# A change to a kernel

A Trainium2 kernel in Tile for eight cores. Each change is traced through the code before it is run; then its result is given, and at the end why.

## The reference

~~~python
import jax, jax.numpy as jnp
from jax import lax
import numpy as np
D_MODEL = 1024
BATCH = 1
SEQ = 256
DEPTH = 4
N_MIXERS = 3
N_A = (DEPTH + 2) // 3
N_B = (DEPTH + 1) // 3
N_C = DEPTH // 3
D_RNN = 1280
A_HEADS = 16
A_HEAD_DIM = D_RNN // A_HEADS
A_CONV = 4
LRU_C = 8.0
D_SGU = D_MODEL
SGU_CHUNK = 128
SGU_GROUPS = 8
SGU_GROUP_DIM = D_SGU // SGU_GROUPS
D_CONV = D_MODEL
C_CONV = 3
D_FF = 4 * D_MODEL
EPS = 1e-6
kernel_name = "hybrid_rglru_sgu_shortconv_trunk"
def _rmsnorm(x, g):
    x32 = x.astype(jnp.float32)
    y = x32 * lax.rsqrt(jnp.mean(x32 * x32, axis=-1, keepdims=True) + EPS)
    return y.astype(x.dtype) * g
def _causal_dwconv(x, w):
    k = w.shape[0]
    return lax.conv_general_dilated(
        x, w[:, None, :].astype(x.dtype), window_strides=(1,),
        padding=[(k - 1, 0)], dimension_numbers=("NWC", "WIO", "NWC"),
        feature_group_count=x.shape[-1])
def _lru_combine(left, right):
    a_l, b_l = left
    a_r, b_r = right
    return a_l * a_r, a_r * b_l + b_r
def _rglru_mixer(h, w_in, conv_w, conv_b, gate_a_w, gate_a_b, gate_x_w, gate_x_b, lam, w_out):
    b, s, _ = h.shape
    gate, xr = jnp.split(h @ w_in, 2, axis=-1)
    gate = jax.nn.gelu(gate)
    xr = _causal_dwconv(xr, conv_w) + conv_b
    xh = xr.reshape(b, s, A_HEADS, A_HEAD_DIM)
    r = jax.nn.sigmoid(jnp.einsum("bshi,hij->bshj", xh, gate_a_w).reshape(b, s, D_RNN) + gate_a_b)
    ig = jax.nn.sigmoid(jnp.einsum("bshi,hij->bshj", xh, gate_x_w).reshape(b, s, D_RNN) + gate_x_b)
    log_a = -LRU_C * r.astype(jnp.float32) * jax.nn.softplus(-lam.astype(jnp.float32))
    a = jnp.exp(log_a)
    u = jnp.sqrt(-jnp.expm1(2.0 * log_a)) * (ig * xr).astype(jnp.float32)
    _, hs = lax.associative_scan(_lru_combine, (a, u), axis=1)
    return (hs.astype(h.dtype) * gate) @ w_out
def _sgu_mixer(h, w_in, norm_g, w_s, s_bias, w_out):
    b, s, _ = h.shape
    z = jax.nn.gelu(h @ w_in)
    u, v = jnp.split(z, 2, axis=-1)
    v = _rmsnorm(v, norm_g)
    n_chunks = s // SGU_CHUNK
    v = v.reshape(b, n_chunks, SGU_CHUNK, SGU_GROUPS, SGU_GROUP_DIM)
    causal = jnp.tril(jnp.ones((SGU_CHUNK, SGU_CHUNK), dtype=bool))
    w_causal = jnp.where(causal[None], w_s, jnp.zeros((), w_s.dtype))
    mixed = jnp.einsum("gts,bnsgc->bntgc", w_causal, v) + s_bias.T[None, None, :, :, None]
    y = u * mixed.reshape(b, s, D_SGU)
    return y @ w_out
def _shortconv_mixer(h, w_in, conv_w, w_out):
    gb, gc, xv = jnp.split(h @ w_in, 3, axis=-1)
    y = gb * _causal_dwconv(gc * xv, conv_w)
    return y @ w_out
def _sqrelu_mlp(h, w1, w2):
    return jnp.square(jax.nn.relu(h @ w1)) @ w2
def setup_float32(seed: int = 0) -> dict:
    key = jax.random.key(0)
    ks = jax.random.split(key, 24)
    f32 = jnp.float32
    def w(k, shape, fan_in):
        return jax.random.normal(k, shape, f32) * (fan_in ** -0.5)
    def gain(k, shape):
        return 1.0 + 0.1 * jax.random.normal(k, shape, f32)
    def bias(k, shape, scale=0.1):
        return scale * jax.random.normal(k, shape, f32)
    a_c = jax.random.uniform(ks[11], (N_A, D_RNN), f32, minval=0.9, maxval=0.999)
    a0 = a_c ** (1.0 / LRU_C)
    a_lambda = jnp.log(a0) - jnp.log1p(-a0)
    return {
        "x": jax.random.normal(ks[0], (BATCH, SEQ, D_MODEL), f32),
        "norm_mix_g": gain(ks[1], (DEPTH, D_MODEL)),
        "norm_mlp_g": gain(ks[2], (DEPTH, D_MODEL)),
        "final_norm_g": gain(ks[3], (D_MODEL,)),
        "a_w_in": w(ks[4], (N_A, D_MODEL, 2 * D_RNN), D_MODEL),
        "a_conv_w": w(ks[5], (N_A, A_CONV, D_RNN), A_CONV),
        "a_conv_b": bias(ks[6], (N_A, D_RNN)),
        "a_gate_a_w": w(ks[7], (N_A, A_HEADS, A_HEAD_DIM, A_HEAD_DIM), A_HEAD_DIM),
        "a_gate_a_b": bias(ks[8], (N_A, D_RNN)),
        "a_gate_x_w": w(ks[9], (N_A, A_HEADS, A_HEAD_DIM, A_HEAD_DIM), A_HEAD_DIM),
        "a_gate_x_b": bias(ks[10], (N_A, D_RNN)),
        "a_lambda": a_lambda,
        "a_w_out": w(ks[12], (N_A, D_RNN, D_MODEL), D_RNN),
        "b_w_in": w(ks[13], (N_B, D_MODEL, 2 * D_SGU), D_MODEL),
        "b_norm_g": gain(ks[14], (N_B, D_SGU)),
        "b_w_s": w(ks[15], (N_B, SGU_GROUPS, SGU_CHUNK, SGU_CHUNK), SGU_CHUNK),
        "b_s_bias": gain(ks[16], (N_B, SGU_GROUPS, SGU_CHUNK)),
        "b_w_out": w(ks[17], (N_B, D_SGU, D_MODEL), D_SGU),
        "c_w_in": w(ks[18], (N_C, D_MODEL, 3 * D_CONV), D_MODEL),
        "c_conv_w": w(ks[19], (N_C, C_CONV, D_CONV), C_CONV),
        "c_w_out": w(ks[20], (N_C, D_CONV, D_MODEL), D_CONV),
        "mlp_w1": w(ks[21], (DEPTH, D_MODEL, D_FF), D_MODEL),
        "mlp_w2": w(ks[22], (DEPTH, D_FF, D_MODEL), D_FF),
    }
def reference_float32(x, norm_mix_g, norm_mlp_g, final_norm_g,
              a_w_in, a_conv_w, a_conv_b, a_gate_a_w, a_gate_a_b, a_gate_x_w, a_gate_x_b, a_lambda, a_w_out,
              b_w_in, b_norm_g, b_w_s, b_s_bias, b_w_out,
              c_w_in, c_conv_w, c_w_out,
              mlp_w1, mlp_w2):
    for i in range(DEPTH):
        kind, j = i % N_MIXERS, i // N_MIXERS
        h = _rmsnorm(x, norm_mix_g[i])
        if kind == 0:
            mix = _rglru_mixer(h, a_w_in[j], a_conv_w[j], a_conv_b[j], a_gate_a_w[j], a_gate_a_b[j],
                               a_gate_x_w[j], a_gate_x_b[j], a_lambda[j], a_w_out[j])
        elif kind == 1:
            mix = _sgu_mixer(h, b_w_in[j], b_norm_g[j], b_w_s[j], b_s_bias[j], b_w_out[j])
        else:
            mix = _shortconv_mixer(h, c_w_in[j], c_conv_w[j], c_w_out[j])
        x = x + mix
        x = x + _sqrelu_mlp(_rmsnorm(x, norm_mlp_g[i]), mlp_w1[i], mlp_w2[i])
    return _rmsnorm(x, final_norm_g)
_drawn_inputs = setup_float32
def setup_float32(seed=0):
    import zlib
    import numpy as np
    out = dict(_drawn_inputs(seed))
    spreads = {}
    factors = {'a_gate_a_b': 4.762}
    for name, (base, spread) in spreads.items():
        noise = np.random.default_rng([zlib.crc32(name.encode()), seed]).standard_normal(out[name].shape)
        drawn = base * np.exp(spread * noise) if base else spread * noise
        out[name] = __import__('jax').numpy.asarray(drawn.astype(out[name].dtype))
    for name, factor in factors.items():
        out[name] = (out[name] * factor).astype(out[name].dtype)
    return out
def setup_inputs():
    return {k: jnp.asarray(v).astype(jnp.bfloat16) for k, v in setup_float32(0).items()}
def reference(**inputs):
    out = reference_float32(**{k: v.astype(jnp.float32) for k, v in inputs.items()})
    return jax.tree.map(lambda v: v.astype(jnp.bfloat16), out)
~~~

## The kernel

This version passes the check below.

~~~python
import concourse.bass as bass
import concourse.tile as tile
from concourse import mybir
BF = mybir.dt.bfloat16
F32 = mybir.dt.float32
ALU = mybir.AluOpType
AF = mybir.ActivationFunctionType
GROUPS = [list(range(8))]
EPS = 1e-6
D = 1024
C0 = 0.7978845608028654
C1 = 0.044715 * C0
MESH = ("core_a", "core_b", "hbm")
def input_shard_spec():
    return {
        "a_conv_w": (None, None, MESH),
        "a_conv_b": (None, MESH),
        "a_gate_a_w": (None, MESH, None, None),
        "a_gate_a_b": (None, MESH),
        "a_gate_x_w": (None, MESH, None, None),
        "a_gate_x_b": (None, MESH),
        "a_lambda": (None, MESH),
        "a_w_out": (None, MESH, None),
        "b_norm_g": (None, MESH),
        "b_w_s": (None, MESH, None, None),
        "b_s_bias": (None, MESH, None),
        "b_w_out": (None, MESH, None),
        "c_conv_w": (None, None, MESH),
        "c_w_out": (None, MESH, None),
        "mlp_w1": (None, None, MESH),
        "mlp_w2": (None, MESH, None),
    }
class Trunk:
    def __init__(self, tc, ins, outs):
        self.tc, self.nc, self.ins, self.out = tc, tc.nc, ins, outs[0]
    def build(self, const, wts, work, xps, zps, ops):
        self.const, self.wts, self.work = const, wts, work
        self.xps, self.zps, self.ops = xps, zps, ops
        self.recv = [[const.tile([128, D], BF, name=f"recv{s}{h}") for h in range(2)] for s in range(4)] * 2
        self.gath = [[const.tile([128, 8, 128], BF, name=f"gath{s}{h}") for h in range(2)] for s in range(4)] * 2
        self.rbc = {s: [const.tile([128, 8, 16], F32, name=f"rbc{s}{h}") for h in range(2)] for s in (2, 4, 6)}
        self.vst = [const.tile([128, 8], F32, name=f"vst{h}") for h in range(2)]
        shared = [t[:] for row in self.recv[:4] + self.gath[:4] + list(self.rbc.values()) for t in row]
        shared += [t[:] for t in self.vst]
        n_sems = 16 + 16 + 6 + 2
        ET = mybir.EngineType
        order = [ET.PE, ET.DVE, ET.Activation, ET.Pool, ET.SP]
        with self.tc.collective(replica_groups=GROUPS, shared_outs=shared, sems=n_sems) as cc:
            self.cc, self.sem_i = cc, 0
            with self.tc.manual_schedule(engines=set(order)):
                self.start()
                self.run()
    def run(self):
        def adv(g, n=1):
            for _ in range(n):
                next(g, None)
        def mix(*turns):
            for g, n in zip(turns[::2], turns[1::2]):
                adv(g, n)
        def unit(g, prev):
            adv(g, 2)
            adv(prev, 2)
            adv(g)
            adv(prev)
            adv(g, 99)
        a0, a1 = [self.mixer_a(0, 0, h) for h in range(2)]
        adv(a0)
        self.first_rb(0)
        self.params_a()
        mix(a0, 2, a1, 1)
        self.first_rb(1)
        self.params_lam()
        mix(a0, 1, a1, 1, a0, 2, a1, 1)
        self.late_loads()
        adv(a1)
        self.late_gains()
        self.warm(8)
        mix(a0, 1, a1, 1, a0, 2, a1, 1, a0, 1, a1, 2, a0, 99)
        o = self.own(0, 0, "M")
        self.warm(5)
        mix(a1, 2, o, 2, a1, 99, o, 1)
        self.warm(2)
        o, m = self.own(0, 1, "M"), self.mlp(1, 0, 0)
        mix(m, 1, o, 2, m, 2, o, 1)
        self.late_constants()
        adv(m, 99)
        unit(self.mlp(1, 0, 1), self.own(1, 0, "B"))
        b0, b1 = [self.mixer_b(2, h) for h in range(2)]
        o = self.own(1, 1, "B")
        mix(b0, 2, o, 2)
        self.warm(4)
        mix(b0, 2, o, 1, b1, 1)
        self.late_diags()
        mix(b0, 1, b1, 1, b0, 1)
        self.warm(1)
        mix(b1, 2, b0, 99)
        o = self.own(2, 0, "M")
        self.warm(4)
        mix(b1, 1, o, 2, b1, 1)
        self.warm(2)
        mix(o, 1, b1, 99)
        unit(self.mlp(3, 1, 0), self.own(2, 1, "M"))
        unit(self.mlp(3, 1, 1), self.own(3, 0, "C"))
        unit(self.mixer_c(4, 0), self.own(3, 1, "C"))
        unit(self.mixer_c(4, 1), self.own(4, 0, "M"))
        unit(self.mlp(5, 2, 0), self.own(4, 1, "M"))
        unit(self.mlp(5, 2, 1), self.own(5, 0, "A"))
        a0, a1 = [self.mixer_a(6, 1, h) for h in range(2)]
        o = self.own(5, 1, "A")
        mix(a0, 3, o, 1, a0, 1, o, 2, a0, 2, a1, 2, a0, 1, a1, 2)
        self.warm(8)
        mix(a0, 2, a1, 1, a0, 1, a1, 3, a0, 99)
        self.warm(5)
        o = self.own(6, 0, "M")
        mix(a1, 2, o, 2, a1, 99, o, 1)
        self.warm(2)
        unit(self.mlp(7, 3, 0), self.own(6, 1, "M"))
        o = self.finish(0)
        unit(self.mlp(7, 3, 1), o)
        adv(o, 99)
        adv(self.finish(1), 99)
    def send(self, dst, src, **pat):
        cc = self.cc
        sem = cc.sems[self.sem_i]
        self.sem_i += 1
        inc = cc.remote_dma_broadcast_einops(dst, src, remote_sem=sem, **pat)
        cc.wait_inc(sem, inc, acquire=[dst])
    def slices(self, name, l, n, width, parts, step):
        t = self.wts.tile([128, 8, len(parts), width], BF, name=name + str(l))
        out = []
        for part in parts:
            src = self.ins[n][l][:, bass.ds(self.pid * width + part * step, width)].rearrange("(k p) c -> p k c", p=128)
            for k in range(0, 8, 4):
                out.append((t[:, k:k + 4, parts.index(part), :], src[:, k:k + 4, :]))
        return t, out
    def rows(self, name, src, n, p, cut=1):
        t = self.wts.tile([p, n, src.shape[-1]], BF, name=name)
        v = src.rearrange("(k p) c -> p k c", p=p)
        return t, [(t[:, k:k + cut, :], v[:, k:k + cut, :]) for k in range(0, n, cut)]
    def weights(self):
        ins = self.ins
        self.pid = self.nc.sync.partition_id()
        self.w_a_in, self.w_a_out, self.w1, self.w2 = [], [], [], []
        loads = {}
        for l in range(2):
            t, p = self.slices("wain", l, "a_w_in", 160, (1, 0), 1280)
            self.w_a_in.append(t)
            t, q = self.rows(f"waout{l}", ins["a_w_out"][l], 2, 80)
            self.w_a_out.append(t)
            loads["A%d" % l] = p + q
        for l in range(4):
            t, p = self.rows(f"w1{l}", ins["mlp_w1"][l], 8, 128)
            self.w1.append(t)
            t, q = self.rows(f"w2{l}", ins["mlp_w2"][l], 4, 128)
            self.w2.append(t)
            q = [(d[:, :, n * 512:n * 512 + 512], v[:, :, n * 512:n * 512 + 512]) for d, v in q for n in range(2)]
            loads["M%d" % l] = p + q
        self.w_b_in, p = self.slices("wbin", 0, "b_w_in", 128, (0, 1), 1024)
        self.w_b_out, q = self.rows("wbout", ins["b_w_out"][0], 1, 128)
        loads["B"] = p + q
        self.w_c_in, p = self.slices("wcin", 0, "c_w_in", 128, (1, 2, 0), 1024)
        self.w_c_out, q = self.rows("wcout", ins["c_w_out"][0], 1, 128)
        loads["C"] = p + q
        return loads
    def load(self, pieces):
        for dst, src in pieces:
            self.nc.sync.dma_start(out=dst, in_=src)
    def load_more(self, n):
        part, self.later = self.later[:n], self.later[n:]
        if part:
            d = part[0][0]
            self.nc.gpsimd.memset(d[0:1, 0:1] if len(d.shape) == 2 else d[0:1, 0:1, 0:1], 0.0)
            self.load(part)
    def start(self):
        nc, ins, C, work = self.nc, self.ins, self.const, self.work
        x = ins["x"][0]
        loads = self.weights()
        self.later = loads["M1"][8:] + loads["C"] + loads["M2"] + loads["A1"] + loads["M3"]
        nc.scalar.preload_act_table_set("natural_log_exp_and_others")
        x_in = []
        p1 = C.tile([32, 128], BF, name="par1")
        p2 = [C.tile([16, 80], BF, name="par2"), C.tile([8, 80], BF, name="par2b")]
        self.par8 = C.tile([80, 24], F32, name="par8T")
        self.dg = C.tile([80, 2, 8, 80], BF, name="dga")
        p3 = C.tile([44, 128], BF, name="par3")
        self.gw = C.tile([81, 2, 2, 2, 80], BF, name="gatew")
        for h in range(2):
            t = C.tile([128, D], BF, name=f"xin{h}")
            nc.scalar.dma_start(out=t[:], in_=x[h * 128:(h + 1) * 128, :])
            x_in.append(t)
            if h == 0:
                nc.scalar.dma_start(out=p1[:], in_=ins["norm_mix_g"].rearrange("l (b p) -> (l b) p", p=128))
        self.load(loads["A0"][0:2])
        x_own = C.tile([16, 2, D], BF, name="xown")
        self.load(loads["A0"][2:])
        for h in range(2):
            nc.sync.dma_start(out=x_own[:, h, :], in_=x[bass.ds(self.pid * 16 + h * 128, 16), :])
        self.load(loads["M0"])
        self.load(loads["B"])
        self.load(loads["M1"][:8])
        idf = C.tile([128, 128], F32, name="identf")
        nc.gpsimd.memset(idf[:], 1.0)
        nc.gpsimd.affine_select(out=idf[:], in_=idf[:], pattern=[[-1, 128]], compare_op=ALU.is_equal, fill=0.0, base=0, channel_multiplier=1)
        nc.gpsimd.dma_start(out=p2[0][:], in_=ins["a_conv_w"].rearrange("l t (h p) -> (l t h) p", p=80))
        nc.gpsimd.dma_start(out=p2[1][0:4, :], in_=ins["a_conv_b"].rearrange("l (h p) -> (l h) p", p=80))
        nc.gpsimd.dma_start(out=p2[1][4:8, :], in_=ins["a_lambda"].rearrange("l (h p) -> (l h) p", p=80))
        self.load_gates(0)
        ws_in = C.tile([128, 128], BF, name="wsin")
        sb_row = C.tile([1, 128], BF, name="sbrow")
        self.late_in = (p3, ws_in, sb_row)
        V = nc.vector
        zeros = C.tile([128, 128], BF, name="zerosb")
        V.memset(zeros[:], 0.0)
        self.zeros = C.tile([128, 512], BF, name="zeros5")
        V.memset(self.zeros[:], 0.0)
        self.spare = self.xps.tile([128, 512], F32, name="spare")
        self.warm(5)
        self.onesm = C.tile([128, 128], BF, name="onesm")
        V.memset(self.onesm[:], 1.0 / D)
        self.ones1 = C.tile([128, 128], F32, name="ones1")
        V.memset(self.ones1[:], 1.0)
        self.onesb = C.tile([1, 128], BF, name="onesb")
        V.memset(self.onesb[:], 1.0)
        self.eps = C.tile([128, 1], F32, name="epst")
        V.memset(self.eps[:], EPS)
        self.ln2 = C.tile([128, 1], F32, name="ln2t")
        V.memset(self.ln2[:], 0.6931471805599453)
        self.tiny = C.tile([128, 1], F32, name="tinyt")
        V.memset(self.tiny[:], 1e-37)
        self.xr = [C.tile([80, 2, 260], BF, name=f"xr{l}") for l in range(2)]
        self.hs = [C.tile([80, 2, 256], F32, name=f"hs{l}") for l in range(2)]
        self.pc = C.tile([128, 258], BF, name="pc")
        for t in self.xr:
            V.memset(t[:, :, 0:3], 0.0)
        V.memset(self.pc[:, 0:2], 0.0)
        self.xc = [C.tile([81, 2, 128], BF, name=f"xc{h}") for h in range(2)]
        for t in self.xc:
            V.memset(t[:], 1.0)
        idb = C.tile([128, 128], BF, name="identb")
        V.tensor_copy(idb[:], idf[:])
        self.idf, self.idb = idf, idb
        self.sel = C.tile([128, 16], F32, name="self32")
        V.tensor_reduce(out=self.sel[:], in_=idf[:].rearrange("p (r t) -> p t r", r=8), axis=mybir.AxisListType.X, op=ALU.add)
        self.selb = C.tile([128, 16], BF, name="selb")
        V.tensor_copy(self.selb[:], self.sel[:])
        self.sel_cur = [self.selb, self.selb]
        self.p2 = p2
        ps = self.zps.tile([128, 128], F32, name="z")
        nc.tensor.matmul(ps[:, 0:32], p1[:], idb[0:32, 0:32], start=True, stop=True)
        self.warm(1)
        self.g_mix = C.tile([128, 32], F32, name="gmix")
        V.tensor_copy(self.g_mix[:], ps[:, 0:32])
        self.h_cur, self.rb_cur, rstd = [], [], []
        for h in range(2):
            ms = C.tile([128, 1], F32, name=f"ms{h}")
            nc.scalar.activation(self.w1[3][:, 0:2, :], x_in[h][:].rearrange("p (a b) -> p a b", a=2), AF.Square, scale=1.0 / 32.0, accum_out=ms[:])
            self.rsqrt(ms[:], ms[:])
            rstd.append(ms)
        for h in range(2):
            hT = work.tile([128, D], BF, name="snd")[:].rearrange("p (b t) -> p b t", b=8)
            for n in range(2):
                ps = self.ops.tile([128, 4, 128], F32, name="o")
                for j in range(4):
                    b = n * 4 + j
                    nc.tensor.matmul(ps[:, j, :], x_in[h][:, b * 128:(b + 1) * 128], idb[:], start=True, stop=True)
                V.tensor_tensor(out=hT[:, n * 4:n * 4 + 4, :], in0=ps[:], in1=self.g_mix[:, n * 4:n * 4 + 4].unsqueeze(2).to_broadcast([128, 4, 128]), op=ALU.mult)
            self.h_cur.append(hT)
            self.warm(2 - h)
        self.rstd0 = rstd
        self.params_taps()
        self.load_gains()
        xp = self.xps.tile([128, 2, 8, 16], F32, name="xp")
        self.xp = [xp[:, h] for h in range(2)]
        nc.tensor.matmul(xp[:], zeros[:], self.zeros[:, 0:256], start=True, stop=True)
        self.xp_init = x_own
    def params_taps(self):
        nc, idb = self.nc, self.idb
        ps = self.zps.tile([128, 128], F32, name="z")
        nc.tensor.matmul(ps[0:80, 0:16], self.p2[0][:], idb[0:16, 0:16], start=True, stop=True)
        nc.scalar.activation(self.par8[:, 0:16], ps[0:80, 0:16], AF.Copy)
        self.diag_a(nc.gpsimd, 0)
    def params_a(self):
        nc, idb = self.nc, self.idb
        ps = self.zps.tile([128, 128], F32, name="z")
        nc.tensor.matmul(ps[0:80, 0:8], self.p2[1][:], idb[0:8, 0:8], start=True, stop=True)
        nc.scalar.activation(self.par8[:, 16:24], ps[0:80, 0:8], AF.Copy)
    def params_lam(self):
        nc, C, V = self.nc, self.const, self.nc.vector
        lam = self.par8[:, 20:24]
        t = C.tile([80, 4], F32, name="lamt")
        t2 = C.tile([80, 4], F32, name="lamt2")
        nc.scalar.activation(t[:], lam, AF.Abs)
        nc.scalar.activation(t[:], t[:], AF.Exp, scale=-1.0)
        nc.scalar.activation(t[:], t[:], AF.Ln, bias=self.ones1[0:80, 0:1])
        V.tensor_scalar(out=t2[:], in0=lam, scalar1=-1.0, scalar2=0.0, op0=ALU.mult, op1=ALU.max)
        V.tensor_tensor(out=t[:], in0=t[:], in1=t2[:], op=ALU.add)
        V.tensor_scalar(out=t[:], in0=t[:], scalar1=16.0, scalar2=1e-37, op0=ALU.mult, op1=ALU.max)
        self.lnc = C.tile([80, 4], F32, name="lnc")
        nc.scalar.activation(self.lnc[:], t[:], AF.Ln)
    def first_rb(self, h):
        ps = self.zps.tile([128, 128], F32, name="z")
        self.nc.tensor.matmul(ps[:], self.rstd0[h][:].to_broadcast([128, 128]), self.idf[:], start=True, stop=True)
        rb = self.work.tile([128, 8, 16], F32, name="rb0")
        self.nc.vector.tensor_copy(rb[:].rearrange("p r t -> p (r t)"), ps[:])
        self.rb_cur.append(rb)
    def load_gates(self, l):
        q = self.nc.gpsimd
        for g, nm in enumerate(("a", "x")):
            q.dma_start(out=self.gw[0:80, l, g, :, :], in_=self.ins[f"a_gate_{nm}_w"][l].rearrange("h i j -> i h j"))
            q.dma_start(out=self.gw[80:81, l, g, :, :], in_=self.ins[f"a_gate_{nm}_b"][l:l + 1].rearrange("o (h j) -> o h j", h=2))
    def init_xp(self, h):
        nc = self.nc
        x_own = self.xp_init
        for b in range(8):
            nc.tensor.matmul(self.xp[h][:, b, :], x_own[:, h, b * 128:(b + 1) * 128], self.idb[0:16, 0:16], start=False, stop=True, skip_group_check=True)
    def warm(self, n):
        for _ in range(n):
            self.nc.tensor.matmul(self.spare[:], self.zeros[:, 0:128], self.zeros[:], start=True, stop=True)
    def diag_a(self, eng, l):
        eng.tensor_tensor(
            out=self.dg[:, l], in0=self.idb[0:80, 0:80].unsqueeze(1).to_broadcast([80, 8, 80]),
            in1=self.par8[:, l * 8:l * 8 + 8].unsqueeze(2).to_broadcast([80, 8, 80]), op=ALU.mult)
    def late_gains(self):
        ps = self.zps.tile([128, 128], F32, name="z")
        self.nc.tensor.matmul(ps[:, 0:44], self.late_in[0][:], self.idb[0:44, 0:44], start=True, stop=True)
        self.par = self.const.tile([128, 44], F32, name="parT")
        self.nc.vector.tensor_copy(self.par[:], ps[:, 0:44])
    def load_gains(self):
        ins, p3 = self.ins, self.late_in[0]
        for o, n, src in ((0, 32, ins["norm_mlp_g"].rearrange("l (b p) -> (l b) p", p=128)), (32, 8, ins["final_norm_g"].rearrange("(b p) -> b p", p=128)),
                          (40, 1, ins["b_norm_g"][:, :]), (41, 3, ins["c_conv_w"][0])):
            self.nc.gpsimd.dma_start(out=p3[o:o + n, :], in_=src)
    def late_loads(self):
        _, ws_in, sb_row = self.late_in
        self.nc.gpsimd.dma_start(out=ws_in[:], in_=self.ins["b_w_s"][0, 0])
        self.nc.gpsimd.dma_start(out=sb_row[:], in_=self.ins["b_s_bias"][0])
        self.load_gates(1)
    def late_diags(self):
        nc, C, idb = self.nc, self.const, self.idb
        self.dc = C.tile([128, 3, 128], BF, name="dgc")
        nc.gpsimd.tensor_tensor(
            out=self.dc[:], in0=idb[:].unsqueeze(1).to_broadcast([128, 3, 128]),
            in1=self.par[:, 41:44].unsqueeze(2).to_broadcast([128, 3, 128]), op=ALU.mult)
        self.diag_a(nc.gpsimd, 1)
    def late_constants(self):
        nc, C, V, idb = self.nc, self.const, self.nc.vector, self.idb
        _, ws_in, sb_row = self.late_in
        ps = self.zps.tile([128, 128], F32, name="z")
        nc.tensor.matmul(ps[:], ws_in[:], idb[:], start=True, stop=True)
        self.wsT = C.tile([128, 128], BF, name="wsT")
        V.tensor_copy(self.wsT[:], ps[:])
        nc.gpsimd.affine_select(out=self.wsT[:], in_=self.wsT[:], pattern=[[1, 128]], compare_op=ALU.is_ge, fill=0.0, base=0, channel_multiplier=-1)
        ps = self.zps.tile([128, 128], F32, name="z")
        nc.tensor.matmul(ps[:], self.onesb[:], sb_row[:], start=True, stop=True)
        self.sbias = C.tile([128, 128], F32, name="sbias")
        V.tensor_copy(self.sbias[:], ps[:])
    def rsqrt(self, out, in_, p=128):
        nc = self.nc
        nc.scalar.activation(out, in_, AF.Ln, bias=self.eps[0:p])
        nc.scalar.activation(out, out, AF.Exp, scale=-0.5)
    def hblk(self, h, b):
        t = self.h_cur[h]
        return t[:, b, :]
    def rb(self, h, p=128, n=1):
        v = self.rb_cur[h][0:p].rearrange("p r t -> p (r t)")
        return v if n == 1 else v.unsqueeze(1).to_broadcast([p, n, 128])
    def project(self, s, h, lhs, rhs):
        nc = self.nc
        snd = self.work.tile([128, D], BF, name="snd")
        ps = [self.ops.tile([128, 512], F32, name="o") for _ in range(2)]
        last = len(lhs) - 1
        first = range(max(1, len(lhs) // 2))
        rest = range(len(first), len(lhs))
        for ks in (first, rest):
            for n in range(2):
                if n and len(lhs) == 1 and ks is first:
                    yield
                for k in ks:
                    nc.tensor.matmul(ps[n][:], lhs[k], rhs(k, slice(n * 512, (n + 1) * 512)), start=k == 0, stop=k == last)
            if ks is first and len(lhs) == 4:
                yield
        nc.scalar.activation(snd[:, 0:512], ps[0][:], AF.Copy)
        nc.vector.tensor_copy(snd[:, 512:1024], ps[1][:])
        self.send(self.recv[s][h][:], snd[:], rearrange="R (S t) f -> S (R t) f")
        self.load_more({(0, 0): 4, (0, 1): 4, (2, 0): 6, (2, 1): 4, (5, 0): 2, (5, 1): 4, (6, 0): 6, (6, 1): 6}.get((s, h), 3))
    def own(self, s, h, nxt):
        nc, work = self.nc, self.work
        xp, r = self.xp[h], self.recv[s][h]
        for b in range(8):
            nc.tensor.matmul(xp[:, b, :], r[:, b * 128:(b + 1) * 128], self.sel_cur[h][:], start=False, stop=True, skip_group_check=True)
        yield
        layer = (s + 1) // 2
        g = self.par[:, 8 * layer:8 * layer + 8] if nxt == "M" else self.g_mix[:, 8 * layer:8 * layer + 8]
        xg = work.tile([128, 8, 16], BF, name="xg")
        nc.vector.tensor_tensor(out=xg[:], in0=xp[:], in1=g.unsqueeze(2).to_broadcast([128, 8, 16]), op=ALU.mult)
        self.send(self.gath[s][h][:], xg[:].rearrange("p b t -> p (b t)"), repeat="R p f -> S p R f")
        self.h_cur[h] = self.gath[s][h][:].rearrange("p r (b t) -> p b r t", b=8)
        sq = work.tile([128, 8, 16], BF, name="sq")
        nc.scalar.activation(sq[:], xp[:], AF.Square)
        yield
        st = self.stats(sq)
        if nxt == "M":
            ri = work.tile([128, 16], F32, name="ri")
            nc.vector.tensor_scalar(out=ri[:], in0=st, scalar1=EPS, scalar2=None, op0=ALU.add)
            nc.vector.reciprocal(out=ri[:], in_=ri[:])
            self.scale_sel(h, ri)
        else:
            rs = work.tile([128, 16], F32, name="rs")
            self.rsqrt(rs[:], st)
            self.send(self.rbc[s + 1][h][:], rs[:], repeat="R p f -> S p R f")
            self.rb_cur[h] = self.rbc[s + 1][h]
            if nxt == "C":
                self.scale_sel(h, rs)
            else:
                self.sel_cur[h] = self.selb
    def stats(self, sq):
        st = self.zps.tile([128, 16], F32, name="z")
        for b in range(8):
            self.nc.tensor.matmul(st[:], self.onesm[:], sq[:, b, :], start=b == 0, stop=b == 7)
        return st[:]
    def scale_sel(self, h, f):
        t = self.work.tile([128, 16], BF, name="selx")
        self.nc.vector.tensor_tensor(out=t[:], in0=self.sel[:], in1=f[:], op=ALU.mult)
        self.sel_cur[h] = t
    def gelu_exp(self, t):
        nc = self.nc
        nc.scalar.activation(t, t, AF.Exp, scale=-2.0 * C1)
        nc.scalar.activation(t, t, AF.Ln, bias=self.ones1[0:t.shape[0], 0:1])
        nc.scalar.activation(t, t, AF.Exp, scale=-1.0)
    def gelu_poly(self, t, x):
        self.nc.vector.scalar_tensor_tensor(out=t, in0=t, scalar=C0 / C1, in1=x, op0=ALU.add, op1=ALU.mult)
    def mlp(self, s, l, h):
        nc = self.nc
        hid = self.work.tile([128, 4, 128], BF, name="hid")
        for f in range(0, 4, 2):
            ps = self.zps.tile([128, 2, 128], F32, name="z")
            for j in range(2):
                for k in range(8):
                    nc.tensor.matmul(ps[:, j, :], self.w1[l][:, k, (f + j) * 128:(f + j + 1) * 128], self.hblk(h, k), start=k == 0, stop=k == 7)
            r = self.work.tile([128, 2, 128], F32, name="relu")
            nc.scalar.activation(r[:], ps[:], AF.Relu)
            nc.vector.tensor_tensor(out=hid[:, f:f + 2, :], in0=ps[:], in1=r[:], op=ALU.mult)
            yield
        yield from self.project(s, h, [hid[:, k, :] for k in range(4)], lambda k, c: self.w2[l][:, k, c])
    def mixer_a(self, s, l, h):
        nc, work = self.nc, self.work
        w = self.w_a_in[l]
        V, S = nc.vector, nc.scalar
        xr, hs, o = self.xr[l], self.hs[l], h * 128
        def proj(part):
            z = self.zps.tile([80, 2, 128], F32, name="z")
            for hd in range(2):
                for k in range(8):
                    nc.tensor.matmul(z[:, hd, :], w[:, k, part, hd * 80:(hd + 1) * 80], self.hblk(h, k), start=k == 0, stop=k == 7)
            return z
        def tile(name):
            return work.tile([80, 2, 128], F32, name=name)
        zx = proj(0)
        yield
        zg = proj(1)
        V.tensor_tensor(out=xr[:, :, 3 + o:131 + o], in0=zx[:], in1=self.rb(h, 80, 2), op=ALU.mult)
        yield
        cv = self.zps.tile([80, 2, 128], F32, name="z")
        for hd in range(2):
            for tap in range(4):
                nc.tensor.matmul(cv[:, hd, :], self.dg[:, l, tap * 2 + hd, :], xr[:, hd, o + tap:o + tap + 128], start=tap == 0, stop=tap == 3)
        gx, gt = tile("a_gx"), tile("a_gt")
        V.tensor_tensor(out=gx[:], in0=zg[:], in1=self.rb(h, 80, 2), op=ALU.mult)
        nc.gpsimd.tensor_tensor(out=gt[:], in0=gx[:], in1=gx[:], op=ALU.mult)
        yield
        xc = self.xc[h]
        for hd in range(2):
            cb = self.par8[:, 16 + l * 2 + hd:17 + l * 2 + hd]
            V.tensor_scalar(out=xc[0:80, hd, :], in0=cv[:, hd, :], scalar1=cb, scalar2=None, op0=ALU.add)
        q = self.zps.tile([80, 2, 2, 128], F32, name="z")
        for g in range(2):
            for hd in range(2):
                nc.tensor.matmul(q[:, g, hd, :], self.gw[:, l, g, hd, :], xc[:, hd, :], start=True, stop=True)
        yield
        self.gelu_poly(gt[:], gx[:])
        e = work.tile([80, 3, 2, 128], F32, name="a_e")
        S.activation(e[:, 0:2], q[:], AF.Exp, scale=-1.0)
        S.activation(e[:, 2], gt[:], AF.Exp, scale=-2.0 * C1)
        yield
        S.activation(e[:], e[:], AF.Ln, bias=self.ones1[0:80, 0:1])
        yield
        ww, a, m, lo = tile("a_w"), tile("a_a"), tile("a_m"), tile("a_lo")
        sg = work.tile([80, 2, 2, 128], F32, name="a_sg")
        for hd in range(2):
            S.activation(ww[:, hd, :], e[:, 0, hd, :], AF.Exp, scale=-1.0, bias=self.lnc[:, l * 2 + hd:l * 2 + hd + 1])
        S.activation(a[:], ww[:], AF.Exp, scale=-0.5)
        V.scalar_tensor_tensor(out=lo[:], in0=ww[:], scalar=2.0, in1=ww[:], op0=ALU.subtract, op1=ALU.mult)
        V.scalar_tensor_tensor(out=m[:], in0=a[:], scalar=2.0, in1=a[:], op0=ALU.mult, op1=ALU.mult)
        V.scalar_tensor_tensor(out=m[:], in0=m[:], scalar=2.0, in1=lo[:], op0=ALU.subtract, op1=ALU.min)
        yield
        S.activation(sg[:], e[:, 1:3], AF.Exp, scale=-1.0)
        V.tensor_tensor(out=lo[:], in0=sg[:, 0], in1=xc[0:80], op=ALU.mult)
        nc.gpsimd.tensor_tensor(out=gt[:], in0=sg[:, 1], in1=gx[:], op=ALU.mult)
        yield
        S.activation(m[:], m[:], AF.Ln, scale=-0.5, bias=self.tiny[0:80])
        S.activation(m[:], m[:], AF.Exp, scale=0.5)
        V.tensor_tensor(out=lo[:], in0=lo[:], in1=m[:], op=ALU.mult)
        yield
        if s == 0:
            self.init_xp(h)
        y = work.tile([80, 2, 128], BF, name="a_y")
        for hd in range(2):
            init = 0.0 if h == 0 else hs[:, hd, o - 1:o]
            V.tensor_tensor_scan(out=hs[:, hd, o:o + 128], data0=a[:, hd, :], data1=lo[:, hd, :], initial=init, op0=ALU.mult, op1=ALU.add)
        for hd in range(2):
            V.tensor_tensor(out=y[:, hd, :], in0=hs[:, hd, o:o + 128], in1=gt[:, hd, :], op=ALU.mult)
        yield
        yield from self.project(s, h, [y[:, k, :] for k in range(2)], lambda k, c: self.w_a_out[l][:, k, c])
    def mixer_b(self, s, h):
        nc, work = self.nc, self.work
        w = self.w_b_in
        z = self.zps.tile([128, 2, 128], F32, name="z")
        for part in range(2):
            for k in range(8):
                nc.tensor.matmul(z[:, part, :], w[:, k, part, :], self.hblk(h, k), start=k == 0, stop=k == 7)
        yield
        x = work.tile([128, 2, 128], F32, name="b_x")
        t = work.tile([128, 2, 128], F32, name="b_t")
        nc.vector.tensor_tensor(out=x[:], in0=z[:], in1=self.rb(h, 128, 2), op=ALU.mult)
        nc.scalar.activation(t[:], x[:], AF.Square)
        self.gelu_poly(t[:], x[:])
        yield
        self.gelu_exp(t[:])
        v = work.tile([128, 128], BF, name="b_v")
        nc.vector.tensor_tensor(out=v[:], in0=t[:, 1], in1=x[:, 1], op=ALU.mult)
        yield
        sq = work.tile([128, 128], BF, name="b_sq")
        nc.scalar.activation(sq[:], v[:], AF.Square)
        ss = self.zps.tile([128, 1], F32, name="z")
        nc.tensor.matmul(ss[:], sq[:], self.onesm[:, 0:1], start=True, stop=True)
        sv = work.tile([128, 1], F32, name="b_sv")
        nc.vector.tensor_copy(sv[:], ss[:])
        self.send(self.vst[h][:], sv[:], repeat="R p f -> S p (R f)")
        vt = self.zps.tile([128, 128], F32, name="z")
        nc.tensor.matmul(vt[:], v[:], self.idb[:], start=True, stop=True)
        u = work.tile([128, 128], F32, name="b_u")
        nc.vector.tensor_tensor(out=u[:], in0=t[:, 0], in1=x[:, 0], op=ALU.mult)
        yield
        rv = work.tile([128, 1], F32, name="b_rv")
        nc.vector.tensor_reduce(out=rv[:], in_=self.vst[h][:], axis=mybir.AxisListType.X, op=ALU.add)
        self.rsqrt(rv[:], rv[:])
        vs = work.tile([128, 128], BF, name="b_vs")
        nc.vector.tensor_scalar(out=vs[:], in0=vt[:], scalar1=rv[:], scalar2=None, op0=ALU.mult)
        mx = self.zps.tile([128, 128], F32, name="z")
        nc.tensor.matmul(mx[:], vs[:], self.wsT[:], start=True, stop=True)
        yield
        m = work.tile([128, 128], F32, name="b_m")
        nc.vector.scalar_tensor_tensor(out=m[:], in0=mx[:], scalar=self.par[:, 40:41], in1=self.sbias[:], op0=ALU.mult, op1=ALU.add)
        y = work.tile([128, 128], BF, name="b_y")
        nc.vector.tensor_tensor(out=y[:], in0=m[:], in1=u[:], op=ALU.mult)
        yield
        yield from self.project(s, h, [y[:]], lambda k, c: self.w_b_out[:, 0, c])
    def mixer_c(self, s, h):
        nc, work = self.nc, self.work
        w, o = self.w_c_in, h * 128
        z = []
        for part in range(3):
            ps = self.zps.tile([128, 128], F32, name="z")
            for k in range(8):
                nc.tensor.matmul(ps[:], w[:, k, part, :], self.hblk(h, k), start=k == 0, stop=k == 7)
            z.append(ps)
        gc, xv, gb = z
        yield
        t = work.tile([128, 128], F32, name="c_t")
        nc.vector.tensor_tensor(out=t[:], in0=self.rb(h), in1=self.rb(h), op=ALU.mult)
        nc.vector.tensor_tensor(out=t[:], in0=gc[:], in1=t[:], op=ALU.mult)
        nc.vector.tensor_tensor(out=self.pc[:, 2 + o:130 + o], in0=xv[:], in1=t[:], op=ALU.mult)
        gbs = work.tile([128, 128], F32, name="c_gb")
        nc.scalar.activation(gbs[:], gb[:], AF.Copy)
        cv = self.zps.tile([128, 128], F32, name="z")
        for tap in range(3):
            nc.tensor.matmul(cv[:], self.dc[:, tap, :], self.pc[:, o + tap:o + tap + 128], start=tap == 0, stop=tap == 2)
        y = work.tile([128, 128], BF, name="c_y")
        nc.vector.tensor_tensor(out=y[:], in0=cv[:], in1=gbs[:], op=ALU.mult)
        yield
        yield from self.project(s, h, [y[:]], lambda k, c: self.w_c_out[:, 0, c])
    def finish(self, h):
        nc, work = self.nc, self.work
        xp, r = self.xp[h], self.recv[7][h]
        for b in range(8):
            nc.tensor.matmul(xp[:, b, :], r[:, b * 128:(b + 1) * 128], self.sel_cur[h][:], start=False, stop=True, skip_group_check=True)
        yield
        sq = work.tile([128, 8, 16], BF, name="sq")
        nc.scalar.activation(sq[:], xp[:], AF.Square)
        xg = work.tile([128, 8, 16], F32, name="fxg")
        nc.vector.tensor_tensor(out=xg[:], in0=xp[:], in1=self.par[:, 32:40].unsqueeze(2).to_broadcast([128, 8, 16]), op=ALU.mult)
        yield
        st = self.stats(sq)
        rs = work.tile([128, 16], F32, name="rs")
        self.rsqrt(rs[:], st)
        y = work.tile([128, 8, 16], BF, name="fy")
        nc.vector.tensor_tensor(out=y[:], in0=xg[:], in1=rs[:].unsqueeze(1).to_broadcast([128, 8, 16]), op=ALU.mult)
        yield
        yo = work.tile([16, D], BF, name="fyo")
        for n in range(2):
            ps = self.ops.tile([128, 512], F32, name="o")
            for j in range(4):
                nc.tensor.matmul(ps[0:16, j * 128:(j + 1) * 128], y[:, n * 4 + j, :], self.idb[:], start=True, stop=True)
            if n:
                nc.vector.tensor_copy(yo[:, 512:1024], ps[0:16, :])
            else:
                nc.scalar.activation(yo[:, 0:512], ps[0:16, :], AF.Copy)
        g = self.gath[7][h][:].rearrange("p r f -> p (r f)")
        self.send(g, yo[:], repeat="R t f -> S (R t) f")
        nc.sync.dma_start(out=self.out[0, h * 128:(h + 1) * 128, :], in_=g)
def kernel(tc, ins, outs):
    trunk = Trunk(tc, ins, outs)
    with (
        tc.sbuf_pool(name="const", bufs=1) as const,
        tc.sbuf_pool(name="wts", bufs=1) as wts,
        tc.sbuf_pool(name="work", bufs=2) as work,
        tc.psum_pool(name="xps", bufs=1) as xps,
        tc.psum_pool(name="zps", bufs=4) as zps,
        tc.psum_pool(name="ops", bufs=2) as ops,
    ):
        trunk.build(const, wts, work, xps, zps, ops)
~~~

## The check

Each version is built for the chip and then run in the instruction-level simulator with its race detector on. The run must end, and the outputs must be finite and agree with the reference within bounds. A version can fail by a data race, a semaphore race, a deadlock, NaN or inf, wrong values, a read of memory that it has not written, or a refusal by the build. The simulator fills memory that was never written with NaN and refuses most reads of bytes that still belong to an earlier tile. Tile gives a tile its slot at its first write; tiles of one tag take their slots in the order in which the code first writes them, while other ready work may be reordered; a deadlock over slots is found when the kernel is built.

## Change 1, to the kernel above

~~~diff
--- before.py
+++ after.py
@@ -42,7 +42,7 @@
         self.vst = [const.tile([128, 8], F32, name=f"vst{h}") for h in range(2)]
         shared = [t[:] for row in self.recv[:4] + self.gath[:4] + list(self.rbc.values()) for t in row]
         shared += [t[:] for t in self.vst]
-        n_sems = 16 + 16 + 6 + 2
+        n_sems = 16 + 17 + 6 + 2
         ET = mybir.EngineType
         order = [ET.PE, ET.DVE, ET.Activation, ET.Pool, ET.SP]
         with self.tc.collective(replica_groups=GROUPS, shared_outs=shared, sems=n_sems) as cc:
@@ -67,17 +67,19 @@
         adv(a0)
         self.first_rb(0)
         self.params_a()
-        mix(a0, 2, a1, 1)
+        adv(a0)
+        self.params_lam()
+        mix(a0, 1, a1, 1, a0, 1)
         self.first_rb(1)
-        self.params_lam()
-        mix(a0, 1, a1, 1, a0, 2, a1, 1)
+        mix(a1, 1, a0, 2, a1, 1)
+        self.load_gains()
         self.late_loads()
         adv(a1)
-        self.late_gains()
-        self.warm(8)
+        self.warm(12)
         mix(a0, 1, a1, 1, a0, 2, a1, 1, a0, 1, a1, 2, a0, 99)
         o = self.own(0, 0, "M")
-        self.warm(5)
+        self.warm(6)
+        self.late_gains()
         mix(a1, 2, o, 2, a1, 99, o, 1)
         self.warm(2)
         o, m = self.own(0, 1, "M"), self.mlp(1, 0, 0)
@@ -92,8 +94,7 @@
         mix(b0, 2, o, 1, b1, 1)
         self.late_diags()
         mix(b0, 1, b1, 1, b0, 1)
-        self.warm(1)
-        mix(b1, 2, b0, 99)
+        mix(b1, 1, b0, 99, b1, 1)
         o = self.own(2, 0, "M")
         self.warm(4)
         mix(b1, 1, o, 2, b1, 1)
@@ -102,13 +103,19 @@
         unit(self.mlp(3, 1, 0), self.own(2, 1, "M"))
         unit(self.mlp(3, 1, 1), self.own(3, 0, "C"))
         unit(self.mixer_c(4, 0), self.own(3, 1, "C"))
+        self.warm(1)
         unit(self.mixer_c(4, 1), self.own(4, 0, "M"))
         unit(self.mlp(5, 2, 0), self.own(4, 1, "M"))
         unit(self.mlp(5, 2, 1), self.own(5, 0, "A"))
         a0, a1 = [self.mixer_a(6, 1, h) for h in range(2)]
         o = self.own(5, 1, "A")
-        mix(a0, 3, o, 1, a0, 1, o, 2, a0, 2, a1, 2, a0, 1, a1, 2)
-        self.warm(8)
+        mix(a0, 3, o, 1, a0, 1, o, 2)
+        self.load_more(8)
+        self.warm(2)
+        mix(a0, 2, a1, 2, a0, 1, a1, 1)
+        self.warm(3)
+        adv(a1)
+        self.warm(3)
         mix(a0, 2, a1, 1, a0, 1, a1, 3, a0, 99)
         self.warm(5)
         o = self.own(6, 0, "M")
@@ -179,9 +186,9 @@
         nc.scalar.preload_act_table_set("natural_log_exp_and_others")
         x_in = []
         p1 = C.tile([32, 128], BF, name="par1")
-        p2 = [C.tile([16, 80], BF, name="par2"), C.tile([8, 80], BF, name="par2b")]
-        self.par8 = C.tile([80, 24], F32, name="par8T")
-        self.dg = C.tile([80, 2, 8, 80], BF, name="dga")
+        p2 = [C.tile([16, 80], BF, name="par2"), C.tile([4, 80], BF, name="par2b")]
+        self.par8 = C.tile([80, 20], F32, name="par8T")
+        self.dg = C.tile([81, 2, 8, 80], BF, name="dga")
         p3 = C.tile([44, 128], BF, name="par3")
         self.gw = C.tile([81, 2, 2, 2, 80], BF, name="gatew")
         for h in range(2):
@@ -202,8 +209,7 @@
         nc.gpsimd.memset(idf[:], 1.0)
         nc.gpsimd.affine_select(out=idf[:], in_=idf[:], pattern=[[-1, 128]], compare_op=ALU.is_equal, fill=0.0, base=0, channel_multiplier=1)
         nc.gpsimd.dma_start(out=p2[0][:], in_=ins["a_conv_w"].rearrange("l t (h p) -> (l t h) p", p=80))
-        nc.gpsimd.dma_start(out=p2[1][0:4, :], in_=ins["a_conv_b"].rearrange("l (h p) -> (l h) p", p=80))
-        nc.gpsimd.dma_start(out=p2[1][4:8, :], in_=ins["a_lambda"].rearrange("l (h p) -> (l h) p", p=80))
+        nc.gpsimd.dma_start(out=p2[1][:], in_=ins["a_lambda"].rearrange("l (h p) -> (l h) p", p=80))
         self.load_gates(0)
         ws_in = C.tile([128, 128], BF, name="wsin")
         sb_row = C.tile([1, 128], BF, name="sbrow")
@@ -227,11 +233,13 @@
         V.memset(self.ln2[:], 0.6931471805599453)
         self.tiny = C.tile([128, 1], F32, name="tinyt")
         V.memset(self.tiny[:], 1e-37)
-        self.xr = [C.tile([80, 2, 260], BF, name=f"xr{l}") for l in range(2)]
+        V.memset(self.dg[:], 0.0)
+        self.xr = [C.tile([81, 2, 260], BF, name=f"xr{l}") for l in range(2)]
         self.hs = [C.tile([80, 2, 256], F32, name=f"hs{l}") for l in range(2)]
         self.pc = C.tile([128, 258], BF, name="pc")
         for t in self.xr:
-            V.memset(t[:, :, 0:3], 0.0)
+            V.memset(t[:], 1.0)
+            V.memset(t[0:80, :, 0:3], 0.0)
         V.memset(self.pc[:, 0:2], 0.0)
         self.xc = [C.tile([81, 2, 128], BF, name=f"xc{h}") for h in range(2)]
         for t in self.xc:
@@ -268,7 +276,6 @@
             self.warm(2 - h)
         self.rstd0 = rstd
         self.params_taps()
-        self.load_gains()
         xp = self.xps.tile([128, 2, 8, 16], F32, name="xp")
         self.xp = [xp[:, h] for h in range(2)]
         nc.tensor.matmul(xp[:], zeros[:], self.zeros[:, 0:256], start=True, stop=True)
@@ -282,11 +289,11 @@
     def params_a(self):
         nc, idb = self.nc, self.idb
         ps = self.zps.tile([128, 128], F32, name="z")
-        nc.tensor.matmul(ps[0:80, 0:8], self.p2[1][:], idb[0:8, 0:8], start=True, stop=True)
-        nc.scalar.activation(self.par8[:, 16:24], ps[0:80, 0:8], AF.Copy)
+        nc.tensor.matmul(ps[0:80, 0:4], self.p2[1][:], idb[0:4, 0:4], start=True, stop=True)
+        nc.scalar.activation(self.par8[:, 16:20], ps[0:80, 0:4], AF.Copy)
     def params_lam(self):
         nc, C, V = self.nc, self.const, self.nc.vector
-        lam = self.par8[:, 20:24]
+        lam = self.par8[:, 16:20]
         t = C.tile([80, 4], F32, name="lamt")
         t2 = C.tile([80, 4], F32, name="lamt2")
         nc.scalar.activation(t[:], lam, AF.Abs)
@@ -308,6 +315,7 @@
         for g, nm in enumerate(("a", "x")):
             q.dma_start(out=self.gw[0:80, l, g, :, :], in_=self.ins[f"a_gate_{nm}_w"][l].rearrange("h i j -> i h j"))
             q.dma_start(out=self.gw[80:81, l, g, :, :], in_=self.ins[f"a_gate_{nm}_b"][l:l + 1].rearrange("o (h j) -> o h j", h=2))
+        q.dma_start(out=self.dg[80:81, l, 6:8, :], in_=self.ins["a_conv_b"][l:l + 1].rearrange("o (h j) -> o h j", h=2))
     def init_xp(self, h):
         nc = self.nc
         x_own = self.xp_init
@@ -318,7 +326,7 @@
             self.nc.tensor.matmul(self.spare[:], self.zeros[:, 0:128], self.zeros[:], start=True, stop=True)
     def diag_a(self, eng, l):
         eng.tensor_tensor(
-            out=self.dg[:, l], in0=self.idb[0:80, 0:80].unsqueeze(1).to_broadcast([80, 8, 80]),
+            out=self.dg[0:80, l], in0=self.idb[0:80, 0:80].unsqueeze(1).to_broadcast([80, 8, 80]),
             in1=self.par8[:, l * 8:l * 8 + 8].unsqueeze(2).to_broadcast([80, 8, 80]), op=ALU.mult)
     def late_gains(self):
         ps = self.zps.tile([128, 128], F32, name="z")
@@ -382,7 +390,7 @@
         nc.scalar.activation(snd[:, 0:512], ps[0][:], AF.Copy)
         nc.vector.tensor_copy(snd[:, 512:1024], ps[1][:])
         self.send(self.recv[s][h][:], snd[:], rearrange="R (S t) f -> S (R t) f")
-        self.load_more({(0, 0): 4, (0, 1): 4, (2, 0): 6, (2, 1): 4, (5, 0): 2, (5, 1): 4, (6, 0): 6, (6, 1): 6}.get((s, h), 3))
+        self.load_more({(0, 0): 4, (0, 1): 4, (2, 0): 6, (2, 1): 4, (5, 0): 2, (5, 1): 4, (6, 0): 4}.get((s, h), 3))
     def own(self, s, h, nxt):
         nc, work = self.nc, self.work
         xp, r = self.xp[h], self.recv[s][h]
@@ -458,7 +466,7 @@
         zx = proj(0)
         yield
         zg = proj(1)
-        V.tensor_tensor(out=xr[:, :, 3 + o:131 + o], in0=zx[:], in1=self.rb(h, 80, 2), op=ALU.mult)
+        V.tensor_tensor(out=xr[0:80, :, 3 + o:131 + o], in0=zx[:], in1=self.rb(h, 80, 2), op=ALU.mult)
         yield
         cv = self.zps.tile([80, 2, 128], F32, name="z")
         for hd in range(2):
@@ -469,9 +477,7 @@
         nc.gpsimd.tensor_tensor(out=gt[:], in0=gx[:], in1=gx[:], op=ALU.mult)
         yield
         xc = self.xc[h]
-        for hd in range(2):
-            cb = self.par8[:, 16 + l * 2 + hd:17 + l * 2 + hd]
-            V.tensor_scalar(out=xc[0:80, hd, :], in0=cv[:, hd, :], scalar1=cb, scalar2=None, op0=ALU.add)
+        V.tensor_copy(xc[0:80], cv[:])
         q = self.zps.tile([80, 2, 2, 128], F32, name="z")
         for g in range(2):
             for hd in range(2):
@@ -565,6 +571,7 @@
                 nc.tensor.matmul(ps[:], w[:, k, part, :], self.hblk(h, k), start=k == 0, stop=k == 7)
             z.append(ps)
         gc, xv, gb = z
+        self.warm(1)
         yield
         t = work.tile([128, 128], F32, name="c_t")
         nc.vector.tensor_tensor(out=t[:], in0=self.rb(h), in1=self.rb(h), op=ALU.mult)
@@ -587,27 +594,32 @@
         yield
         sq = work.tile([128, 8, 16], BF, name="sq")
         nc.scalar.activation(sq[:], xp[:], AF.Square)
-        xg = work.tile([128, 8, 16], F32, name="fxg")
+        xg = work.tile([128, 8, 16], BF, name="xg")
         nc.vector.tensor_tensor(out=xg[:], in0=xp[:], in1=self.par[:, 32:40].unsqueeze(2).to_broadcast([128, 8, 16]), op=ALU.mult)
         yield
-        st = self.stats(sq)
-        rs = work.tile([128, 16], F32, name="rs")
-        self.rsqrt(rs[:], st)
-        y = work.tile([128, 8, 16], BF, name="fy")
-        nc.vector.tensor_tensor(out=y[:], in0=xg[:], in1=rs[:].unsqueeze(1).to_broadcast([128, 8, 16]), op=ALU.mult)
+        st = self.zps.tile([16, 1], F32, name="z")
+        for b in range(8):
+            nc.tensor.matmul(st[:], sq[:, b, :], self.onesm[:, 0:1], start=b == 0, stop=b == 7)
+        rs = work.tile([16, 1], F32, name="frs")
+        self.rsqrt(rs[:], st[:], 16)
         yield
         yo = work.tile([16, D], BF, name="fyo")
-        for n in range(2):
-            ps = self.ops.tile([128, 512], F32, name="o")
-            for j in range(4):
-                nc.tensor.matmul(ps[0:16, j * 128:(j + 1) * 128], y[:, n * 4 + j, :], self.idb[:], start=True, stop=True)
-            if n:
-                nc.vector.tensor_copy(yo[:, 512:1024], ps[0:16, :])
-            else:
-                nc.scalar.activation(yo[:, 0:512], ps[0:16, :], AF.Copy)
         g = self.gath[7][h][:].rearrange("p r f -> p (r f)")
-        self.send(g, yo[:], repeat="R t f -> S (R t) f")
-        nc.sync.dma_start(out=self.out[0, h * 128:(h + 1) * 128, :], in_=g)
+        ps = [self.ops.tile([128, 512], F32, name="o") for _ in range(2)]
+        for b in range(8):
+            nc.tensor.matmul(ps[b // 4][0:16, b % 4 * 128:(b % 4 + 1) * 128], xg[:, b, :], self.idb[:], start=True, stop=True)
+        nc.scalar.activation(yo[:, 0:512], ps[0][0:16, :], AF.Copy, scale=rs[:])
+        nc.vector.tensor_scalar(out=yo[:, 512:1024], in0=ps[1][0:16, :], scalar1=rs[:], scalar2=None, op0=ALU.mult)
+        out = self.out[0, h * 128:(h + 1) * 128, :]
+        if h == 0:
+            self.send(g, yo[:], repeat="R t f -> S (R t) f")
+            nc.sync.dma_start(out=out, in_=g)
+            self.warm(5)
+        else:
+            for n, q in enumerate((nc.sync, nc.scalar)):
+                c = slice(n * 512, (n + 1) * 512)
+                self.send(g[:, c], yo[:, c], repeat="R t f -> S (R t) f")
+                q.dma_start(out=out[:, c], in_=g[:, c])
 def kernel(tc, ins, outs):
     trunk = Trunk(tc, ins, outs)
     with (
~~~

### Trace

1. Hunks in order.
- `n_sems` goes from 40 to 41.
- `run`: `params_lam`, `first_rb(1)`, `load_gains` and `late_gains` move; the counts and places of `warm` change; one `mix` is reordered; `load_more(8)` is added before the second A mixer.
- `start`: `par2b` is [4,80], `par8` is [80,20], `dg` is [81,2,8,80].
- The conv bias DMA into `p2[1][0:4]` goes; lambda fills all of `p2[1]`.
- `V.memset(self.dg[:], 0.0)` is added; `xr` becomes 81 partitions with ones, and zeros in `[0:80,:,0:3]`.
- `params_a` and `params_lam` use columns 16:20.
- `load_gates` gains a DMA into `dg[80:81, l, 6:8, :]`.
- `diag_a` writes `dg[0:80, l]`; the `load_more` table loses (6,1) and lowers (6,0).
- `mixer_a` writes `xr[0:80]` and copies `cv` to `xc` with no bias add.
- `mixer_c` adds a `warm`; `finish` scales after the transpose and sends half 1 in two pieces.

2. Semaphore count. `project` sends 8 x 2 = 16. `own` sends `gath` for s = 0..6, two halves, 14. `finish(0)` sends 1 and `finish(1)` sends 2, so 17. `rbc` is sent for B, C and A, two halves, 6; `vst` 2. The total is 41, equal to `16 + 17 + 6 + 2`. Each send takes its own entry through `self.sem_i += 1`, so no two share one.

3. Conv bias as a weight row. In `mixer_a` the matmul is `self.dg[:, l, tap * 2 + hd, :]` against `xr[:, hd, o + tap:...]`, now with 81 contraction rows. Row 80 of `xr` is 1.0 from `V.memset(t[:], 1.0)`, untouched by the writes to `[0:80]`. So `cv` gains the sum over taps of `dg[80, l, tap*2+hd, :]`. Taps 0 to 2 should hold 0 there, and tap 3, indices 6 and 7, the bias. That is algebraically right if the row holds those values when it is read. Who writes row 80, and in what order?

4. Writers of `dg` row 80 in program order. In `start`, after the two `p2` DMAs, comes `self.load_gates(0)`. Its last line now issues `q.dma_start(out=self.dg[80:81, l, 6:8, :], in_=self.ins["a_conv_b"][l:l + 1]...)` with l = 0. Next come `ws_in`, `sb_row`, `V = nc.vector`, `zeros`, `warm(5)`, `onesm`, ..., `tiny`, and only then `V.memset(self.dg[:], 0.0)`. The memset spans all 81 partitions, both layers and all eight indices. It therefore covers `dg[80, 0, 6:8, :]`, which the earlier DMA wrote.

5. Does anything restore the row? `diag_a(nc.gpsimd, 0)` writes only `self.dg[0:80, l]`. `load_gates(1)` from `late_loads` uses l = 1 and writes `dg[80:81, 1, 6:8, :]`, after the memset. Nothing calls `load_gates(0)` again. With dependencies taken from the written order, the write-after-write pair makes the memset wait for the DMA's completion, then zero it. So at layer 0 the row is 0 for every tap and the conv bias is absent. The overlap is tracked and ordered, so it shows as a wrong value rather than a race; the bytes are written and finite.

6. Size of the loss. `a_conv_b` has deviation 0.1, and `xr` after the convolution is near 1. The scan accumulates a constant coherently: with `a` around 0.975, sqrt(1 - a^2) is about 0.22 and the sum of powers about 40, so DC gain is near 9, times the input gate of about 0.5. A lost 0.1 shifts `hs` by about 0.4, comparable with its own random part of about 0.5. Both `r` and `ig` also see a changed input. After gating and `w_out` this is a few tenths on a residual near 1 at the first mixer, and it passes through every later layer. That is far beyond bf16 rounding. Layer 3 has its bias through `load_gates(1)`.

7. Lambda columns. `params_a` makes [80,4] from `p2[1]`, whose four rows are (l h). `lam = self.par8[:, 16:20]`, and `lnc` index `l*2+hd` matches. `params_lam` runs after `params_a` and before the `ww` stage. This agrees.

8. Gains. `load_gains` is now issued before `late_gains`, which makes `self.par`. Its first reader is the second stage of `own(0, 0, "M")`, a generator whose body starts only in `mix(a1, 2, o, 2, ...)`, after `late_gains`. The name exists in time.

9. Tag `z`, four slots, in the new first part: `zx0`, rb0, lambda, `zg0`, `cv0`, `zx1`, `q0`, rb1, `zg1`. `cv0` comes after `zx0` is consumed by the `xr` write; `zg1` comes after `cv0` is read by `V.tensor_copy(xc[0:80], cv[:])`. `cv1` comes after `zx1` is consumed, and `q1` comes after `q0`, whose exp is emitted earlier. No cycle arises.

10. Weight loads. `self.later` has 8 + 7 + 16 + 6 + 16 = 53 pieces. Through (5,1) 42 are issued, `load_more(8)` gives 50, and (6,0) the last 3. A1 ends at piece 37 and M3 completes before `mlp(7, 3, ...)`. The gpsimd memset target there is a three-dimensional `w1[3]` piece, so indexing holds.

11. `finish`. `st` is [16,1] from `sq[:, b, :]` and one column of `onesm`, giving the mean square per token. `rs` is [16,1] and scales 16 token rows: `AF.Copy, scale=rs[:]` on ScalarE, `scalar1=rs[:]` on VectorE. The ScalarE pages allow a per-partition scale pointer. `xg` keeps the shape and dtype of `own`'s tag. Half 1 sends disjoint columns with separate semaphores, each followed by its own output DMA.

12. Weighing. The zeroing in steps 4 and 5 happens on every schedule that keeps the written dependencies, and nothing printed refuses the build or stops the run before it. The remaining places close. The forecast is finite output that lacks the layer 0 conv bias and departs from the reference; the only doubt is the width of the unseen bounds.

Verdict before the run: it gives wrong values (chance of passing: 4 in 100).

### Result

The version gave wrong values.

~~~text
AssertionError: relative error 3.305307e-01 > 2e-2
assert 0.33053066818551835 < 0.02
~~~

## Trying a fix

Steps 4 and 5 of the trace found this fault: the memset of `dg` follows the layer 0 bias DMA of `load_gates(0)`. The relative error 3.305307e-01 against 2e-2 fits the lost bias of step 6. The repair must zero `dg` before that DMA.

~~~diff
--- before.py
+++ after.py
@@ -211,4 +211,5 @@
         nc.gpsimd.dma_start(out=p2[0][:], in_=ins["a_conv_w"].rearrange("l t (h p) -> (l t h) p", p=80))
         nc.gpsimd.dma_start(out=p2[1][:], in_=ins["a_lambda"].rearrange("l (h p) -> (l h) p", p=80))
+        nc.vector.memset(self.dg[:], 0.0)
         self.load_gates(0)
         ws_in = C.tile([128, 128], BF, name="wsin")
@@ -234,5 +235,4 @@
         self.tiny = C.tile([128, 1], F32, name="tinyt")
         V.memset(self.tiny[:], 1e-37)
-        V.memset(self.dg[:], 0.0)
         self.xr = [C.tile([81, 2, 260], BF, name=f"xr{l}") for l in range(2)]
         self.hs = [C.tile([80, 2, 256], F32, name=f"hs{l}") for l in range(2)]
~~~

The zeroing now precedes every write to `dg`. The DMA into `dg[80:81, 0, 6:8, :]` waits for it, and `diag_a` writes only partitions 0 to 79, so row 80 keeps zeros for taps 0 to 2 and the bias for tap 3. No tile, semaphore or send is added. The Pool queue waits for one early VectorE memset, which itself waits for nothing. A smaller numerical fault hidden behind the large error is the remaining risk. Chance of passing: 93 in 100.

The patched version passed the check.

The pass confirms that the order of clear and bias load was the fault behind the failed bound, and it leaves the rest of the change standing. The patch cures the fault: layer 0's row now keeps its bias, and every part of the change remains. The bias load now waits for the clear. Layer 1's row needs no mending. The patched version was not run on a chip.

## Why change 1 failed

Of two ordered writes to the same bytes the later one stands, and Tile keeps the order in which the code writes them, so no race shows. Before the change `dg` had no clear and no row 80, and the bias came from `par8` through `scalar1=cb`. A chip running the failing program would lose the same bias (not run).

The trace in hindsight. The forecast was right. Steps 4 and 5 decided it, and both hold. Step 1 misplaces one line: `self.load_more(8)` comes after four advances of `a0`, inside the second A mixer and not before it. Step 10's count is unaffected, since 42 pieces are already issued by then and A1 ends at piece 37. Step 6 is an estimate of size, not a computed error. The result closes step 12's doubt about "the width of the unseen bounds": the bound is 2e-2 and the error about 0.33. The patched version keeps the rest of the change and passes, so the places closed in steps 7 to 11 pass the check together, though none was run alone.

To carry over. When a change adds a clear of a whole tile and also loads one row of it by DMA, find every writer of that row in written order, and check that the clear comes before the load for each layer index.
